# A change to a kernel

A Trainium2 kernel in raw Bass. Each change is traced through the code before it is run; then its result is given, and at the end why.

## The inputs

From the reference program:

~~~python
D_MODEL = 1024
BATCH = 1
SEQ = 512
DEPTH = 2
DEC_BATCH = 1
DEC_SEQ = 32
PAST_LEN = 256
CHUNK = 64
D_MIX = D_MODEL
D_POOL = D_MIX // 4
POOL_WINDOWS = (2, 4, 8, 16)
POOL_GROUP = D_POOL // len(POOL_WINDOWS)
POOL_HIST = max(POOL_WINDOWS) - 1
D_CONF = (D_MIX - D_POOL) // 2
CONF_WIDTH = 31
D_SC = D_MIX - D_POOL - D_CONF
SC_WIDTH = 3
D_IN = D_POOL + 2 * D_CONF + 3 * D_SC
PEER_HEADS = 8
PEER_NKEYS = 128
PEER_EXPERTS = PEER_NKEYS * PEER_NKEYS
PEER_TOPK = 16
PEER_DKEY = 128
PEER_DHALF = PEER_DKEY // 2
PEER_BLOCK = 128
EPS = 1e-6
kernel_name = 'hybrid_pool_conformer_shortconv_peer_step'
_drawn_inputs = setup_inputs
def setup_inputs(seed: int = 0) -> dict:
    key = jax.random.key(seed)
    ks = jax.random.split(key, 24)
    def nrm(k, shape, scale):
        return jax.random.normal(k, shape, jnp.float32) * scale
    return {
        'x_prompt': nrm(ks[0], (BATCH, SEQ, D_MODEL), 1.0),
        'x_sample': nrm(ks[1], (DEC_BATCH, DEC_SEQ, D_MODEL), 1.0),
        'state_pool': nrm(ks[2], (DEPTH, DEC_BATCH, POOL_HIST, D_POOL), 1.0),
        'state_dwconv': nrm(ks[3], (DEPTH, DEC_BATCH, CONF_WIDTH - 1, D_CONF), 0.5),
        'state_shortconv': nrm(ks[4], (DEPTH, DEC_BATCH, SC_WIDTH - 1, D_SC), 1.0),
        'g_mix': 1.0 + nrm(ks[5], (DEPTH, D_MODEL), 0.02),
        'w_in': nrm(ks[6], (DEPTH, D_MODEL, D_IN), D_MODEL ** -0.5),
        'w_pool': nrm(ks[7], (DEPTH, len(POOL_WINDOWS), POOL_GROUP, POOL_GROUP), POOL_GROUP ** -0.5),
        'pool_scale': 1.0 + nrm(ks[8], (DEPTH, D_POOL), 0.02),
        'w_dw': nrm(ks[9], (DEPTH, CONF_WIDTH, D_CONF), CONF_WIDTH ** -0.5),
        'b_dw': nrm(ks[10], (DEPTH, D_CONF), 0.02),
        'ln_g': 1.0 + nrm(ks[11], (DEPTH, D_CONF), 0.02),
        'ln_b': nrm(ks[12], (DEPTH, D_CONF), 0.02),
        'w_sc': nrm(ks[13], (DEPTH, SC_WIDTH, D_SC), SC_WIDTH ** -0.5),
        'w_out': nrm(ks[14], (DEPTH, D_MIX, D_MODEL), D_MIX ** -0.5),
        'g_ffn': 1.0 + nrm(ks[15], (DEPTH, D_MODEL), 0.02),
        'w_q': nrm(ks[16], (DEPTH, D_MODEL, PEER_HEADS * PEER_DKEY), D_MODEL ** -0.5),
        'sub_keys': nrm(ks[17], (DEPTH, PEER_HEADS, 2, PEER_NKEYS, PEER_DHALF), PEER_DHALF ** -0.5),
        'expert_u': nrm(ks[18], (DEPTH, PEER_EXPERTS, D_MODEL), D_MODEL ** -0.5),
        'expert_v': nrm(ks[19], (DEPTH, PEER_EXPERTS, D_MODEL), PEER_HEADS ** -0.5),
        'g_final': 1.0 + nrm(ks[20], (D_MODEL,), 0.02),
    }
def setup_inputs(seed=0):
    import zlib
    import numpy as np
    out = dict(_drawn_inputs(seed))
    spreads = {}
    factors = {'ln_b': 2.804, 'g_final': 2.953}
    for name, (base, spread) in spreads.items():
        noise = np.random.default_rng([zlib.crc32(name.encode()), seed]).standard_normal(out[name].shape)
        drawn = base * np.exp(spread * noise) if base else spread * noise
        out[name] = __import__('jax').numpy.asarray(drawn.astype(out[name].dtype))
    for name, factor in factors.items():
        out[name] = (out[name] * factor).astype(out[name].dtype)
    return out
~~~

## The kernel

This version passes the check below. Parts that the changes do not touch are left out, as marked.

~~~python
import math
from contextlib import ExitStack
import concourse.bass as bass
from concourse import mybir
ALU = mybir.AluOpType
ACT = mybir.ActivationFunctionType
AX = mybir.AxisListType
F32 = mybir.dt.float32
U32 = mybir.dt.uint32
I32 = mybir.dt.int32
P = 128
RING = 13
GROUP = 8
TICKS = 42
EPS = 1e-6
LOWEST = -3.0e38
NORM, NORM_ROWS, TURN_X, HT_SET, PROJ_A, PROJ_B, GATE_SIGMOID, HISTORY, GLU = 0, 1, 2, 3, 4, 6, 6, 6, 7
CONV, PROJ_C, KEEP_B, POOLING, TURN_B, POOL_MIX, SH_COPY, POOL_KEEP, SHORT, MEAN, CENTRE = 8, 8, 9, 9, 10, 10, 11, 11, 12, 12, 13
OUT_A, OUT_B, SQUARE, VAR, SCALE, SILU, REPEAT, OUT_C, STATES, X1 = 13, 14, 14, 15, 16, 17, 18, 18, 19, 19
# ... lines 20 to 42 stand in the diff
          6: [(0, 25, 5, 56, 84), (25, 35, 5, 84, 128)], 7: [(0, 36, 6, 0, 128), (37, 42, 7, 0, 14)],
# ... lines 44 to 51 left out
def build(nc, A, O):
    DEPTH, D = A["g_mix"].shape
    SEQ, LS = A["x_prompt"].shape[1], A["x_sample"].shape[1]
    DP, DC, DSC = A["state_pool"].shape[3], A["state_dwconv"].shape[3], A["state_shortconv"].shape[3]
    HP, HC, HS = A["state_pool"].shape[2], A["state_dwconv"].shape[2], A["state_shortconv"].shape[2]
    NE = A["expert_u"].shape[1]
    HEADS, NK, DH = A["sub_keys"].shape[1], A["sub_keys"].shape[3], A["sub_keys"].shape[4]
    TOPK = 16
    KPICK = HEADS * TOPK
# ... lines 61 to 65 left out
    ITEMS = len(ORDER)
    COPIES = P // LS
    SPICK = KPICK // COPIES
    HALVES = 2 * GROUP
    assert (CP, CC, CS, DC8, KPICK, NK, DH, COPIES, SPICK) == (2, 3, 3, 8, 128, 128, 64, 4, 32)
    assert sorted(ORDER) == [(l, k) for l in range(DEPTH) for k in range(TILES)]
    def layer(m):
        return ORDER[m][0]
# ... lines 74 to 77 left out
    def width(m):
        return LS if is_sample(m) else P
# ... lines 80 to 84 left out
        return sum(outputs_state(i) for i in range(m + 1))
    def samples(m):
        return sum(is_sample(i) for i in range(m + 1))
    def pairs(m):
# ... lines 89 to 94 stand in the diff
        return 2 * m + 3 + q
# ... lines 96 to 99 left out
    def share(weight, t0, t1, lo, hi, tick):
        if not t0 <= tick < t1:
            return range(0)
        whole = sum(weight[t0:t1])
        return range(*(lo + math.floor((hi - lo) * sum(weight[t0:t]) / whole + 1e-9) for t in (tick, tick + 1)))
# ... lines 105 to 122 stand in the diff
        engine.wait_ge(s_row[AT[key] % RING], 16 * (AT[key] // RING + 1))
    def done(engine, key):
        engine.wait_ge(s_free[AT[key] % RING], AT[key] // RING + 1)
    def last_u(n):
        return "u", n, picks(n) - 1
# ... lines 128 to 134 stand in the diff
        return 4 if is_sample(v) else 1
# ... lines 136 to 138 left out
    def groups_at(n, tick):
        after = v_at(n, tick + 1) if tick + 1 < TICKS else v_at(n + 1, 0)
# ... lines 141 to 147 stand in the diff
        return [(i, v) for i, (what, v, _, at) in enumerate(X_PLAN) if at == (n, tick) and what != "norm"]
# ... lines 149 to 159 left out
    with ExitStack() as ctx:
# ... lines 161 to 164 left out
        def sem(name):
            return ctx.enter_context(nc.semaphore(name))
# ... lines 167 to 170 left out
        rows = sb("rows", [P, RING, D])
        xb = sb("x_mix", [P, D])
        x_out = sb("x_out", [P, D])
# ... lines 174 to 180 left out
        strip = sb("strip", [P, (HALVES + 1) * LS])
        coefT = sb("coefT", [P, 2, P])
        ids = sb("ids", [P, KPICK], U32)
        idsT = sb("idsT", [P, 2, P], U32)
        gates = sb("gates", [P, KPICK])
        dots = sb("dots", [P, KPICK])
        coef = gates
        idf = [gates] + [dots] * (ITEMS - 1)
        best = sb("best", [P, KPICK])
        ident = sb("ident", [P, P])
# ... lines 191 to 218 left out
        tv = work[:, 1024:1088].rearrange("p (h q k) -> p h q k", h=2, q=2)
        ti = work[:, 1088:1152].bitcast(U32).rearrange("p (h q k) -> p h q k", h=2, q=2)
        tif = work[:, 1152:1216].rearrange("p (h q k) -> p h q k", h=2, q=2)
        bj = work[:, 1216:1248].bitcast(U32).rearrange("p (h k) -> p h k", h=2)
# ... lines 223 to 229 stand in the diff
        p_u, p_val, p_gate = tri(psB[:, 0:256]), tri(psB[:, 256:640]), tri(psB[:, 640:1024])
        p_sh, p_sb = tri(psA[:, 0:384]), tri(psA[:, 384:768])
        p_sc01, p_sc2 = tri(psA[:, 768:1024]), tri(psB[:, 896:1024])
        p_conv = tri(psB[:, 0:384])
# ... lines 234 to 242 stand in the diff
            return range(TAPS * (tick - CONV), min(TAPS * (tick - CONV + 1), HC + 1))
# ... lines 244 to 265 left out
        s_k1st = sem("second_keys_stored")
# ... lines 267 to 273 left out
        s_pC = sem("third_projection_made")
# ... lines 275 to 280 stand in the diff
        s_x = sem("x_loaded")
# ... lines 282 to 317 left out
        s_e = sem("gate_logits")
        s_exp = sem("gate_exp")
        s_ids = sem("ids_ready")
        s_idf = sem("expert_numbers_made")
        s_iT = sem("expert_numbers_turned")
        s_idsT = sem("turned_ids_ready")
        s_row = [sem(f"row_landed_{j}") for j in range(RING)]
        s_free = [sem(f"row_done_{j}") for j in range(RING)]
        s_gelu = sem("gelu_done")
        s_coef = sem("coefficients_made")
        s_cturn = sem("coefficients_turned")
        s_cT = sem("turned_coefficients_kept")
        s_strip = sem("coefficients_laid_out")
# ... lines 331 to 335 left out
        dve_step = sem("dve_step")
# ... lines 337 to 352 left out
        def _(sp):
# ... lines 354 to 383 left out
            def load_x(m):
# ... lines 385 to 391 left out
                for q in range(loads(m)):
                    n = width(m)
# ... lines 394 to 400 stand in the diff
            def store_states(m):
                l, o = layer(m), "sample" if is_sample(m) else "prompt"
# ... lines 403 to 406 left out
            def mixer(m, tick):
                if tick == 0 and is_sample(m):
                    load_states(m)
                if tick == STD2 and outputs_state(m):
                    store_states(m)
                if tick == X1:
                    sp.wait_ge(s_x1, m + 1)
                    sp.dma_start(x_mid[rows_of(m), :], xb[0:width(m), :]).then_inc(s_xst, 16)
                if tick == LOAD_X and m + 1 < ITEMS:
                    load_x(m + 1)
                if tick == LOAD_X and m == 0:
                    sp.wait_ge(s_k1, 1)
                    sp.dma_start(keys_1, x_out[:, :]).then_inc(s_k1st, 16)
# ... lines 420 to 422 left out
            def edges(n, tick):
                for i, v in loads_at(n, tick):
                    if i:
# ... lines 426 to 431 stand in the diff
                for i, v in sums_at(n, tick):
                    if X_PLAN[i][0] == "sum":
# ... lines 434 to 436 left out
                for i, v in norms_at(n, tick):
                    sp.wait_ge(s_fin, NORMS.index(v) + 1)
                    k = ORDER[v][1]
                    dst = O["y_sample"][0] if is_sample(v) else O["y_prompt"][0, k * P:(k + 1) * P, :]
# ... lines 441 to 478 left out
            sp.wait_ge(s_nso, 48 * state_count(ITEMS - 1))
            sp.wait_ge(s_xst, 16 * ITEMS)
        @block.gpsimd
        def _(pool):
            nc.gpsimd.memset(w_pool[:, :, :], 0.0).then_inc(s_wpz, 1)
            nc.gpsimd.memset(ident[:, :], 0.0).then_inc(s_const, 1)
            nc.gpsimd.iota(iota_i[:, :], pattern=[[1, TOPK]], base=0, channel_multiplier=0).then_inc(s_const, 1)
# ... lines 486 to 488 left out
            for at, (kind, m, i) in enumerate(FETCHES):
                j = at % RING
                if kind == "u":
                    if i % SPICK == 0:
# ... lines 493 to 502 stand in the diff
                if at >= RING:
                    pool.wait_ge(s_free[j], at // RING)
# ... lines 505 to 508 left out
        def _(act):
            steps = [0]
            def step(ins):
                ins.then_inc(act_step, 1)
                steps[0] += 1
            def settle():
                act.wait_ge(act_step, steps[0])
            def rms_std(src, junk, out, n, done):
                step(nc.scalar.activation(junk, src, ACT.Square, accum_out=stat[0:n, out:out + 1]))
                settle()
                nc.scalar.activation(stat[0:n, out + 1:out + 2], stat[0:n, out:out + 1], ACT.Sqrt,
                                     bias=eps[0:n, :], scale=1.0 / D).then_inc(done, 1)
            def norm_rows(m, col, inverted, done):
# ... lines 522 to 524 left out
                nc.scalar.activation(xn, xb[:, :], ACT.Copy, scale=stat[:, col + 1:col + 2]).then_inc(done, 1)
            def keep_keys():
                act.wait_ge(s_ktT, 1)
                nc.scalar.copy(keys[:, :, :].rearrange("p h n -> p (h n)"), acc[:, :]).then_inc(s_kset, 1)
                nc.scalar.copy(x_out[:, :], psH[:, :]).then_inc(s_k1, 1)
            def mixer(m, tick):
                l = layer(m)
                L = width(m)
# ... lines 533 to 544 stand in the diff
                    nc.scalar.activation(sig[:, :, 0:L], p_gate[:, :, 0:L], ACT.Sigmoid).then_inc(s_sig, 1)
                if tick == KEEP_B and m:
                    act.wait_ge(s_pC, m + 1)
                    nc.scalar.copy(hT[:, :, :], tri(psA[:, :])).then_inc(s_pBc, 1)
                if tick == (SH_COPY if m else KEEP_B):
# ... lines 550 to 553 left out
                    nc.scalar.copy(shc[:, :, 0:L], p_sh[:, :, 0:L]).then_inc(s_sh, 1)
                if tick == POOL_KEEP:
# ... lines 556 to 560 left out
                    act.sem_inc(s_yp, 1)
# ... lines 562 to 568 left out
                if tick == SILU:
# ... lines 570 to 574 left out
                    act.sem_inc(s_yb, 1)
# ... lines 576 to 580 left out
                if tick == SCORES:
# ... lines 582 to 585 left out
                    for q in range(2):
                        cols = slice(512 * q, 512 * q + 512)
                        nc.scalar.copy(xb[:, cols], psB[:, cols]).then_inc(s_qt, 1)
                    for q in range(2):
                        act.wait_ge(s_qtT, turned(m, q))
# ... lines 591 to 612 stand in the diff
                nc.scalar.copy(dst, src).then_inc(s_strip, 1)
# ... lines 614 to 620 left out
            def first_products():
# ... lines 622 to 627 left out
                act.sem_inc(s_p2, 1)
            def first_queries():
                for pair in range(HEADS // 2):
                    act.wait_ge(s_qry, pair + 1)
# ... lines 632 to 638 left out
            for tick in range(SCORES):
                mixer(0, tick)
                if tick == GATE_SIGMOID:
                    first_products()
# ... lines 643 to 651 stand in the diff
                        keep_coefficients(v)
                    for i, v in norms_at(n, tick):
                        final_std(i, v)
# ... lines 655 to 661 stand in the diff
                return nc.tensor.transpose(out, in_, ident[0:n, 0:n])
            def turn_tile(m, out, in_):
                if not is_sample(m):
                    return turn(out[:, 0:P], in_[:, :])
                for q in range(COPIES):
# ... lines 667 to 672 stand in the diff
                for l in range(DEPTH):
# ... lines 674 to 705 left out
            def mixer(m, tick):
# ... lines 707 to 714 left out
                if tick == TURN_X:
                    pe.wait_ge(s_xn, m + 1)
                    for c in range(DC8):
                        last = turn(psA[:, c * P:(c + 1) * P], xn[:, c * P:(c + 1) * P])
# ... lines 719 to 724 stand in the diff
                    for k in range(4 * (tick - PROJ_A), 4 * (tick - PROJ_A) + 4):
# ... lines 726 to 731 left out
                    if tick == PROJ_A + 1:
# ... lines 733 to 735 left out
                        for c in range(DC8):
                            last = turn(psB[:, c * P:(c + 1) * P], upper[:, c * P:(c + 1) * P])
                        last.then_inc(s_pA, 1)
# ... lines 739 to 744 stand in the diff
                            nc.tensor.matmul(psA[:, half:half + 512], hT[:, k, :], w_in[:, k, D + half:D + half + 512],
# ... lines 746 to 791 left out
                if tick == OUT_C:
# ... lines 793 to 804 left out
                    yield
# ... lines 806 to 811 stand in the diff
                        last = turn(psB[:, c * P:(c + 1) * P], xn[:, c * P:(c + 1) * P])
# ... lines 813 to 825 left out
                if tick == SCORES:
# ... lines 827 to 836 left out
                    for q, dst, made in ((0, psB, s_sc), (1, psA, s_sc2)):
                        yield
                        pe.wait_ge(s_qT, copied(m, q))
                        for h in range(4 * q, 4 * q + 4):
                            for half in range(2):
# ... lines 842 to 845 left out
                                last = nc.tensor.matmul(to[t, o:o + NK], qT[r, h, t], keys[r, h, :],
# ... lines 847 to 863 stand in the diff
                    at = AT["v", v, i]
# ... lines 865 to 878 stand in the diff
# ... lines 879 to 949 left out
# ... lines 950 to 965 stand in the diff
                                add_tokens(tokens[:some])
# ... lines 967 to 970 left out
        def _(dve):
            steps = [0]
            def step(ins):
                ins.then_inc(dve_step, 1)
                steps[0] += 1
            def settle(back=0):
                if steps[0] > back:
                    dve.wait_ge(dve_step, steps[0] - back)
            def chain(ins):
                step(ins)
                settle()
# ... lines 982 to 1093 left out
            def top16(some):
                back = len(some) - 1
                n = 512 // len(some)
                rest = [left[:, i * n:i * n + values.shape[-1]] for i, (values, _, _) in enumerate(some)]
                for values, out_v, _ in some:
                    step(nc.vector.max(out_v[:, 0:8], values))
                for values, out_v, out_i in some:
                    settle(back)
                    step(nc.vector.max_index(out_i[:, 0:8], out_v[:, 0:8], values))
                yield
                for (values, out_v, _), r in zip(some, rest):
                    step(nc.vector.match_replace(r, out_v[:, 0:8], values, LOWEST))
                yield
                for (_, out_v, _), r in zip(some, rest):
                    settle(back)
                    step(nc.vector.max(out_v[:, 8:16], r))
                for (_, out_v, out_i), r in zip(some, rest):
                    settle(back)
                    step(nc.vector.max_index(out_i[:, 8:16], out_v[:, 8:16], r))
                settle()
            def top_keys(m, pair):
                q = pair // 2
                src = psA if q else psB
                some = [(h, half) for h in range(2) for half in range(2)]
# ... lines 1118 to 1128 stand in the diff
                for h in range(2):
                    step(nc.vector.tensor_tensor(
                        cand[:, h, :, :], tv[:, h, 0, :].unsqueeze(2).to_broadcast([P, TOPK, TOPK]),
                        tv[:, h, 1, :].unsqueeze(1).to_broadcast([P, TOPK, TOPK]), ALU.add))
                settle()
                yield from top16([(cand[:, h, :, :].rearrange("p a b -> p (a b)"),
                        best[:, (2 * pair + h) * TOPK:(2 * pair + h + 1) * TOPK], bj[:, h, :])
                       for h in range(2)])
            def experts(m, pair):
                step(nc.vector.tensor_scalar(ab[:, 0, :, :], bj[:, :, :], 4, None, ALU.logical_shift_right))
                step(nc.vector.tensor_scalar(ab[:, 1, :, :], bj[:, :, :], TOPK - 1, None, ALU.bitwise_and))
                settle()
                chain(nc.vector.tensor_copy(abf[:, :, :, :], ab[:, :, :, :]))
                for half in range(2):
                    step(nc.vector.tensor_tensor(
                        onehot[half], abf[:, half, :, :].unsqueeze(3).to_broadcast([P, 2, TOPK, TOPK]),
                        iota_f[:, 0:TOPK].unsqueeze(1).unsqueeze(1).to_broadcast([P, 2, TOPK, TOPK]), ALU.is_equal))
                yield
                for half in range(2):
                    settle(1)
                    step(nc.vector.tensor_tensor(
                        onehot[half], onehot[half],
                        tif[:, :, half, :].unsqueeze(2).to_broadcast([P, 2, TOPK, TOPK]), ALU.mult))
                yield
                for half in range(2):
                    settle(1)
                    step(nc.vector.tensor_reduce(ij[:, half, :, :], onehot[half], AX.X, ALU.add))
                settle()
                o = 2 * pair * TOPK
                chain(nc.vector.scalar_tensor_tensor(
# ... lines 1159 to 1172 stand in the diff
                dve.sem_inc(s_e, 1)
# ... lines 1174 to 1194 stand in the diff
                    dve.wait_ge(s_std1, m + 1)
                    invert_std(0).then_inc(s_inv1, 1)
                if tick == HT_SET:
                    if is_sample(m):
# ... lines 1199 to 1204 left out
                        dve.sem_inc(s_hist, 1)
                        yield
                    dve.wait_ge(s_t1, m + 1)
                    scale_turned(psA, l, 0).then_inc(s_hT, 1)
# ... lines 1209 to 1251 left out
                if tick == STATES and outputs_state(m):
# ... lines 1253 to 1257 left out
                    dve.sem_inc(s_nsc, 1)
                if tick == X1:
                    dve.wait_ge(s_mix, m + 1)
                    nc.vector.tensor_tensor(xb[:, :], psA[:, :], xb[:, :], ALU.add).then_inc(s_x1, 1)
# ... lines 1262 to 1264 left out
                if tick == HT2_SET:
                    dve.wait_ge(s_t2, m + 1)
                    scale_turned(psB, l, DC8).then_inc(s_hT2, 1)
                if ROUTE <= tick < FINISH:
                    pair, stage = divmod(tick - ROUTE, 3)
# ... lines 1270 to 1273 left out
                if tick == FINISH + 1:
# ... lines 1275 to 1284 stand in the diff
                if r == 0:
                    dve.wait_ge(s_h, n + 1)
                landed(dve, ("u", n, r))
                nc.vector.tensor_tensor_reduce(rows[:, j, :], rows[:, j, :], psH[:, :], 1.0, 0.0,
                                               ALU.mult, ALU.add, dots[:, r:r + 1]).then_inc(s_free[j], 1)
            def take_sums(i, v):
# ... lines 1291 to 1293 left out
                nc.vector.tensor_tensor(x_out[0:n, :], acc[0:n, :], x_out[0:n, :], ALU.add).then_inc(s_yend, 1)
            def final_norm(v):
# ... lines 1296 to 1299 left out
                nc.vector.scalar_tensor_tensor(out=x_out[0:n, :], in0=x_out[0:n, :], scalar=stat[0:n, col + 1:col + 2],
                                               in1=xb[0:n, :], op0=ALU.mult, op1=ALU.mult).then_inc(s_fin, 1)
# ... lines 1302 to 1310 left out
            channels()
# ... lines 1312 to 1322 stand in the diff
                        take_sums(i, v)
                    for v in ended(n, tick, WEIGH):
# ... lines 1325 to 1331 stand in the diff
                                take_row(n, picked.pop(0)[2])
# ... lines 1333 to 1339 left out
def kernel(**inputs):
# ... lines 1341 to 1346 left out
    for name in _INS:
        a = _np.ascontiguousarray(inputs[name])
        arrays[f"in_{name}"] = a
        ins[name] = nc.dram_tensor(f"in_{name}", a.shape, _mybir.dt.from_np(a.dtype), kind="ExternalInput").ap()
# ... lines 1351 to 1353 left out
    for _ in range(2):
# ... lines 1355 to 1361 left out
~~~

## The check

Each version is built for the chip and then run in the instruction-level simulator with its race detector on. The run must end, and the outputs must be finite and agree with the reference within bounds. A version can fail by a data race, a semaphore race, a deadlock, NaN or inf, wrong values, a read of memory that it has not written, or a refusal by the build. The simulator fills memory that was never written with NaN and refuses most reads of bytes that still belong to an earlier tile.

## Change 1, to the kernel above

~~~diff
--- before.py
+++ after.py
@@ -20,23 +20,24 @@
 STD2, NORM2, TURN_X1, HT2_SET, QUERY, SCORES, ROUTE, FINISH, LOAD_X = 20, 21, 22, 23, 24, 26, 27, 39, 28
 TURN_H = 40
 CONV_TICKS = 4
-EARLY = {ROUTE + 5: (0, 12), ROUTE + 8: (12, 24)}
-TAKEN = 24
+QUARTERS = 4
+GELU_AT = (4, 6, 14, 25)
+U_QUARTERS = [8] * 4 + [16] * 2 + [5, 5, 2, 2, 2, 2, 7, 7] + [4] + [3] * 8 + [2, 2]
+V_QUARTERS = [0] * 5 + [32] + [0] + [4, 6, 6, 6, 6, 2, 2] + [0] + [1, 1, 1, 2, 1, 1, 1, 1, 1, 2, 3, 3] + [2] * 4 + [3] * 10 + [0]
+PARKED = 3
 ORDER = [(0, 0), (0, 1), (0, 2), (0, 3), (0, 4), (1, 0), (1, 1), (1, 4), (1, 2), (1, 3)]
 U_WEIGHT = [0, 5, 5, 6, 7, 7, 7, 7] + [0] * 34
 U_LONG = [0, 6, 6, 7, 7, 8, 7, 8, 0, 0, 0, 0, 1, 6, 6] + [5] * 9 + [7, 7] + [0] * 16
 V_WEIGHT = [4, 3, 3, 2, 3, 3, 3, 3, 6, 7, 7, 7, 6] + [2] * 11 + [3, 3, 3, 5] + [5] * 11 + [3, 3, 3]
-V_FIRST = [0] * 8 + [11, 17, 12, 12, 8, 5, 5, 3, 3, 3, 8, 3, 3, 3, 3, 3, 11, 11, 4] + [9] * 12 + [0, 0, 1]
 V_ALONE = [2, 2, 2, 2, 3, 3, 3, 3, 7, 8, 7, 7, 5, 2, 3, 2, 3, 2, 4, 2, 2, 2, 2, 2, 6, 6, 2] + [4] * 8 + [2, 0, 4, 4, 2, 2, 2]
 V_LATE = [3, 3, 3, 5] + [5] * 10 + [3, 3, 3]
 V_CONV = [1] * 8 + [6] * 4 + [0] * 13 + V_LATE
 V_SHORT = [0.5] * 8 + [6] * 4 + [0] * 13 + V_LATE
 V_LIGHT = [1] * 8 + [4] * 4 + [0.5] * 13 + V_LATE
-V_OWN = {0: V_FIRST, 1: V_CONV, 3: V_LIGHT, 4: V_ALONE, 5: V_SHORT, 6: V_LIGHT, 7: V_ALONE, 8: V_SHORT}
-U_END = [8, 26, 26, 26, 8, 26, 26, 8, 26, 26]
+V_OWN = {0: V_QUARTERS, 1: V_CONV, 3: V_LIGHT, 4: V_ALONE, 5: V_SHORT, 6: V_LIGHT, 7: V_ALONE, 8: V_SHORT}
+U_END = [25, 26, 26, 26, 8, 26, 26, 8, 26, 26]
 GELU, WEIGH, TURN = 0, 1, 2
-AT_ONCE = {GELU: 0, WEIGH: 0, TURN: 1}
-V_PLAN = {0: [(10, 42, 0, 0, 96)], 1: [(0, 25, 0, 96, 128), (29, 42, 1, 0, 56)],
+V_PLAN = {0: [(0, 42, 0, 0, sum(V_QUARTERS))], 1: [(0, 25, 0, sum(V_QUARTERS), 128), (29, 42, 1, 0, 56)],
           2: [(0, 25, 1, 56, 128), (29, 42, 2, 0, 56)],
           3: [(0, 25, 2, 56, 84), (25, 35, 2, 84, 128)], 4: [(0, 36, 3, 0, 128), (37, 42, 4, 0, 14)],
           5: [(1, 14, 4, 14, 32), (29, 42, 5, 0, 56)],
@@ -89,6 +90,14 @@
         return 1 if is_sample(m) else HEADS // 2
     def routed(m, pair):
         return sum(pairs(i) for i in range(m)) + pair + 1
+    def parts(m):
+        return range(QUARTERS) if m == 0 else range(1)
+    def upto(m, part=None):
+        if m == 0:
+            return QUARTERS if part is None else part + 1
+        return QUARTERS + m
+    def columns(m, part):
+        return slice(SPICK * part, SPICK * (part + 1)) if m == 0 else slice(0, picks(m))
     def queried(m):
         return m + HEADS // 2
     def copied(m, q):
@@ -105,18 +114,21 @@
     def picks(n):
         return SPICK if is_sample(n) else KPICK
     def u_at(n, tick):
+        if n == 0:
+            return [("u", 0, r) for r in range(sum(U_QUARTERS[:tick]), sum(U_QUARTERS[:tick + 1]))]
         return [("u", n, r) for r in share(U_LONG if U_END[n] > 8 else U_WEIGHT, 0, U_END[n], 0, picks(n), tick)] if 0 <= n < ITEMS else []
-    def taken_at(n, tick):
-        if n:
-            return u_at(n, tick)
-        return [("u", 0, r) for r in share(U_WEIGHT, 0, U_END[0], TAKEN, KPICK, tick)]
     def v_at(n, tick):
         weight = V_OWN.get(n, V_WEIGHT)
         return [("v", v, i) for t0, t1, v, lo, hi in V_PLAN.get(n, ()) for i in share(weight, t0, t1, lo, hi, tick)]
     def merged(some, others):
         both = [((i + 0.5) / len(part), p, key) for p, part in enumerate((some, others)) for i, key in enumerate(part)]
         return [key for _, _, key in sorted(both)]
-    FETCHES = [key for n in range(ITEMS + 1) for tick in range(TICKS) for key in merged(u_at(n, tick), v_at(n, tick))]
+    def opening():
+        first, second = ([key for tick in ticks for key in u_at(0, tick)] for ticks in (range(4), range(4, 6)))
+        some = [key for tick in range(6) for key in v_at(0, tick)]
+        return first[:-PARKED - 1] + merged(first[-PARKED - 1:], some[:PARKED]) + merged(second, some[PARKED:])
+    FETCHES = opening() + [key for n in range(ITEMS + 1) for tick in range(0 if n else 6, TICKS)
+                           for key in merged(u_at(n, tick), v_at(n, tick))]
     AT = {key: i for i, key in enumerate(FETCHES)}
     assert len(AT) == sum(picks(v) + width(v) for v in range(ITEMS))
     def landed(engine, key):
@@ -128,7 +140,10 @@
     def last_v(v):
         return "v", v, width(v) - 1
     def place(v, i):
-        return i % 4, i // 4
+        return i % 4, i % 32 // 4 if v == 0 else i // 4
+    def index_column(v, i):
+        a, b = place(v, i)
+        return SPICK * (i // LS) + 8 * a + b if v == 0 else per_band(v) * a + b
     def per_band(v):
         return width(v) // 4
     def bands(v):
@@ -141,7 +156,9 @@
         return [(v, i // GROUP) for _, v, i in after if i % GROUP == 0]
     assert [g for n in range(ITEMS + 1) for tick in range(TICKS) for g in groups_at(n, tick)] == GROUPS
     def ended(n, tick, ago):
-        return [n] if n < ITEMS and tick == U_END[n] + (ago if n else AT_ONCE[ago]) else []
+        return [n] if 0 < n < ITEMS and tick == U_END[n] + ago else []
+    def weighed_at(n, tick):
+        return [p for p, at in enumerate(GELU_AT) if (n, tick) == (0, at)]
     def loads_at(n, tick):
         return [(i, v) for i, (_, v, at, _) in enumerate(X_PLAN) if at == (n, tick)]
     def sums_at(n, tick):
@@ -223,7 +240,10 @@
         ab = work[:, 1248:1312].bitcast(U32).rearrange("p (q h k) -> p q h k", q=2, h=2)
         abf = work[:, 1312:1376].rearrange("p (q h k) -> p q h k", q=2, h=2)
         ij = work[:, 1376:1440].rearrange("p (q h k) -> p q h k", q=2, h=2)
-        laid = strip[:, LS - 1:LS - 1 + HALVES * LS].rearrange("p (s o) -> p s o", o=LS)[:, :, 0]
+        def laid_off(q):
+            turn, o = divmod(LS - 1 + q, LS)
+            return strip[:, LS * turn:LS * (turn + HALVES)].rearrange("p (s o) -> p s o", o=LS)[:, :, o]
+        laid = laid_off(0)
         psA, psB, psH, acc = ps("psA"), ps("psB"), ps("psH"), ps("acc")
         def tri(ap):
             return ap.rearrange("p (c t) -> p c t", t=P)
@@ -234,9 +254,12 @@
         p_mean, p_var = psB[:, 0:128], psB[:, 128:256]
         p_ya = tri(psB[:, 512:768])
         q0 = [tri(ps[:, o:o + 256]) for ps in (psB, psH) for o in (0, 512)]
-        def scores0(pair, h, half):
+        def scores0(pair, h, half, kept=False):
             o = 512 * half + 256 * (pair == 3) + NK * h
-            return (psA, acc, psB, psB)[pair][:, o:o + NK]
+            return (psA, acc, x_out if kept else psB, x_out if kept else psB)[pair][:, o:o + NK]
+        ids_turned = [tri(psA[:, :])[:, 0, 0:LS], tri(acc[:, :])[:, 0, 0:LS], tri(psA[:, :])[:, 0, 0:LS],
+                      tri(psA[:, :])[:, 0, LS:2 * LS]]
+        coef_turned = [acc[:, 512:512 + LS], psA[:, 512:512 + LS], psB[:, 768:768 + LS], psH[:, 0:LS]]
         p_u0, p_c2 = tri(psH[:, 0:256]), acc[:, 512:640]
         TAPS = HC // CONV_TICKS + 1
         def taps_of(tick):
@@ -275,6 +298,7 @@
         s_mix = sem("x_projected_out")
         s_qry = sem("queries_made")
         s_sc2 = sem("last_scores_made")
+        s_sck = sem("first_tile_last_scores_kept")
         s_hst = sem("states_loaded")
         s_hstT = sem("states_turned")
         s_hist = sem("histories_set")
@@ -394,7 +418,7 @@
                     sp.dma_start(xb[q * n:(q + 1) * n, :], x_source(m)).then_inc(s_x, 16)
             def load_states(m):
                 l = layer(m)
-                sp.wait_ge(s_idsT, m)
+                sp.wait_ge(s_idsT, upto(m - 1))
                 sp.dma_start(upper[0:HP, 0:DP], A["state_pool"][l, 0]).then_inc(s_hst, 16)
                 sp.dma_start(upper[0:HC, DP:DP + DC], A["state_dwconv"][l, 0]).then_inc(s_hst, 16)
                 sp.dma_start(upper[0:HS, DP + DC:D], A["state_shortconv"][l, 0]).then_inc(s_hst, 16)
@@ -426,6 +450,7 @@
                         sp.wait_ge(s_xost, moved(i))
                     else:
                         sp.wait_ge(s_k1st, 16)
+                        sp.wait_ge(s_ids, routed(0, QUARTERS - 1))
                     sp.wait_ge(s_xst, 16 * (v + 1))
                     for chip, dram in banded(v, x_mid[rows_of(v), :]):
                         sp.dma_start(chip, dram).then_inc(s_xo, 16)
@@ -493,10 +518,11 @@
                         pool.wait_ge(s_ids, routed(m, i // SPICK))
                     table, index = eu, ids[:, i:i + 1]
                 else:
-                    if i == 0:
-                        pool.wait_ge(s_idsT, m + 1)
-                    a, b = place(m, i)
-                    t = per_band(m) * a + b
+                    if m == 0 and i % LS == 0:
+                        pool.wait_ge(s_idsT, upto(0, i // LS))
+                    elif i == 0:
+                        pool.wait_ge(s_idsT, upto(m))
+                    t = index_column(m, i)
                     table, index = ev, idsT[:, m % 2, t:t + 1]
                 if at == RING - 1:
                     pool.wait_ge(s_sc2, 1)
@@ -533,12 +559,14 @@
                 if tick == NORM:
                     act.wait_ge(s_x, x_loads(m))
                     if m:
-                        act.wait_ge(s_idsT, m)
+                        act.wait_ge(s_idsT, upto(m - 1, 0))
                     rms_std(xb[:, :], psA[:, :], 0, P, s_std1)
                 if tick == NORM_ROWS:
                     norm_rows(m, 0, s_inv1, s_xn)
                 if tick == PROJ_A + 1 and m:
                     act.wait_ge(s_pAt, m)
+                    if m == 1:
+                        act.wait_ge(s_ids, routed(0, QUARTERS - 1))
                     nc.scalar.copy(upper, psB[:, :]).then_inc(s_pAc, 1)
                 if tick == GATE_SIGMOID:
                     act.wait_ge(s_pA, m + 1)
@@ -591,22 +619,47 @@
                         nc.scalar.copy(qT[:, 4 * q:4 * q + 4, :], tri(psA[:, 512 * q:512 * q + 512]))\
                             .then_inc(s_qT, 1)
                 if tick == FINISH:
-                    act.wait_ge(s_e, m + 1)
-                    logit = best[:, 0:picks(m)]
-                    nc.scalar.activation(logit, logit, ACT.Exp).then_inc(s_exp, 1)
-            def gelu_of(n):
-                done(act, last_u(n))
-                cols = picks(n)
-                nc.scalar.activation(dots[:, 0:cols], dots[:, 0:cols], ACT.Gelu).then_inc(s_gelu, 1)
+                    exponents(m, 0)
+            def exponents(m, part):
+                act.wait_ge(s_e, upto(m, part))
+                logit = best[:, columns(m, part)]
+                nc.scalar.activation(logit, logit, ACT.Exp).then_inc(s_exp, 1)
+            def gelu_of(n, part=0):
+                cols = columns(n, part)
+                done(act, ("u", n, cols.stop - 1))
+                nc.scalar.activation(dots[:, cols], dots[:, cols], ACT.Gelu).then_inc(s_gelu, 1)
             def keep_coefficients(n):
-                act.wait_ge(s_cturn, n + 1)
+                act.wait_ge(s_cturn, upto(n))
                 nc.scalar.copy(coefT[:, n % 2, 0:width(n)], psH[:, 0:width(n)]).then_inc(s_cT, 1)
+            def keep_quarter(part):
+                act.wait_ge(s_cturn, upto(0, part))
+                nc.scalar.copy(coefT[:, 0, LS * part:LS * (part + 1)], coef_turned[part]).then_inc(s_cT, 1)
+            def keep_scores():
+                act.wait_ge(s_sc2, 1)
+                act.wait_ge(s_k1st, 16)
+                nc.scalar.copy(x_out[:, :], psB[:, :]).then_inc(s_sck, 1)
+            def lay_out_quarter(g):
+                part, g4 = divmod(g, LS // GROUP)
+                act.wait_ge(s_cT, upto(0, part))
+                if g >= 2:
+                    done(act, ("v", 0, GROUP * (g - 1) - 1))
+                for q in range(COPIES):
+                    r = slice(q * LS, (q + 1) * LS)
+                    dst = laid_off(q)[r, g % 2 * GROUP:(g % 2 + 1) * GROUP].rearrange("p (b a) -> p b a", a=4)
+                    src = coefT[r, 0, LS * part:LS * (part + 1)].rearrange("p (a b) -> p b a", a=4)
+                    step(nc.scalar.copy(dst, src[:, 2 * g4:2 * g4 + 2, :]))
+                settle()
+                act.sem_inc(s_strip, 1)
             def lay_out(v, g):
                 k = GROUPS.index((v, g))
-                act.wait_ge(s_cT, v + 1)
+                act.wait_ge(s_cT, upto(v))
                 if k >= 2:
                     u, before = GROUPS[k - 2]
                     done(act, ("v", u, GROUP * (before + 1) - 1))
+                if v == 1 and g < 2:
+                    for q in range(1, COPIES):
+                        step(nc.scalar.copy(laid_off(q)[:, k % 2 * GROUP:(k % 2 + 1) * GROUP], strip[:, 0:GROUP]))
+                    settle()
                 dst, src = laid[:, k % 2 * GROUP:(k % 2 + 1) * GROUP], coefT[:, v % 2, 0:width(v)]
                 dst = dst.rearrange("p (b a) -> p b a", a=4)
                 src = src.rearrange("p (a b) -> p b a", a=4)[:, g * GROUP // 4:(g + 1) * GROUP // 4, :]
@@ -643,9 +696,18 @@
                 if tick == NORM2:
                     keep_keys()
             first_queries()
-            mixer(0, FINISH)
+            keep_scores()
+            exponents(0, 0)
             for n in range(ITEMS + 2):
                 for tick in range(TICKS):
+                    if (n, tick) == (0, 3):
+                        exponents(0, 1)
+                    if (n, tick) == (0, 5):
+                        exponents(0, 2)
+                        exponents(0, 3)
+                    for part in weighed_at(n, tick):
+                        gelu_of(0, part)
+                        keep_quarter(part)
                     for v in ended(n, tick, GELU):
                         gelu_of(v)
                     for v in ended(n, tick, TURN):
@@ -655,7 +717,10 @@
                     if n + 1 < ITEMS:
                         mixer(n + 1, tick)
                     for v, g in groups_at(n, tick):
-                        lay_out(v, g)
+                        if v:
+                            lay_out(v, g)
+                        else:
+                            lay_out_quarter(g)
         @block.tensor
         def _(pe):
             def turn(out, in_, n=P):
@@ -667,6 +732,18 @@
                     r = slice(q * LS, (q + 1) * LS)
                     last = nc.tensor.matmul(out[r, 0:LS], in_[r, 0:SPICK], ident[r, r], start=True, stop=True)
                 return last
+            def turn_quarter(out, in_, part):
+                for q in range(COPIES):
+                    last = nc.tensor.matmul(out[q * LS:(q + 1) * LS, :], in_[:, SPICK * part:SPICK * (part + 1)],
+                                            ident[:, :].rearrange("p (j q) -> p q j", q=COPIES)[:, q, :],
+                                            start=True, stop=True)
+                return last
+            def turn_quarter_ids(part):
+                pe.wait_ge(s_idf, upto(0, part))
+                turn_quarter(ids_turned[part], idf[0], part).then_inc(s_iT, 1)
+            def turn_quarter_coefficients(part):
+                pe.wait_ge(s_coef, upto(0, part))
+                turn_quarter(coef_turned[part], coef, part).then_inc(s_cturn, 1)
             def params():
                 pe.wait_ge(s_const, 3)
                 pe.wait_ge(s_gn, 16 * 3 * DEPTH)
@@ -719,6 +796,8 @@
                     last.then_inc(s_t1, 1)
                 if tick == PROJ_A:
                     pe.wait_ge(s_hT, m + 1)
+                    if m == 1:
+                        pe.wait_ge(s_sck, 1)
                     if is_sample(m):
                         pe.wait_ge(s_hist, samples(m))
                 if tick in (PROJ_A, PROJ_A + 1):
@@ -739,6 +818,9 @@
                 if m == 0 and tick in (PROJ_B, PROJ_B + 1):
                     for k in range(4 * (tick - PROJ_B), 4 * (tick - PROJ_B) + 4):
                         last = project(m, psA, D, k)
+                if m == 1 and tick == PROJ_B:
+                    pe.wait_ge(s_idsT, QUARTERS)
+                    pe.wait_ge(s_cT, upto(0, 1))
                 if m and tick in (PROJ_B, PROJ_B + 1):
                     for k in range(4 * (tick - PROJ_B), 4 * (tick - PROJ_B) + 4):
                         for half in (0, 512):
@@ -806,6 +888,8 @@
                     project_out(m, 4, False, True)
                 if tick == TURN_X1:
                     pe.wait_ge(s_xn2, m + 1)
+                    if m == 1:
+                        pe.wait_ge(s_cT, upto(0, 2))
                     if outputs_state(m):
                         pe.wait_ge(s_nsc, state_count(m))
                     for c in range(DC8):
@@ -847,17 +931,17 @@
                                                         start=True, stop=True)
                         last.then_inc(made, 1)
                 if tick == FINISH:
-                    pe.wait_ge(s_idf, m + 1)
+                    pe.wait_ge(s_idf, upto(m))
                     turn_tile(m, psA, idf[m]).then_inc(s_iT, 1)
             def turn_h(n):
                 if n:
-                    pe.wait_ge(s_cT, n)
+                    pe.wait_ge(s_cT, upto(n - 1))
                 pe.wait_ge(s_hT2, n + 1)
                 for c in range(DC8):
                     last = turn(psH[:, c * P:(c + 1) * P], hT[:, c, :])
                 last.then_inc(s_h, 1)
             def turn_coefficients(n):
-                pe.wait_ge(s_coef, n + 1)
+                pe.wait_ge(s_coef, upto(n))
                 turn_tile(n, psH, coef).then_inc(s_cturn, 1)
             def add_tokens(some):
                 for _, v, i in some:
@@ -865,14 +949,17 @@
                     k = GROUPS.index((v, i // GROUP))
                     if i == 0 and v:
                         pe.wait_ge(s_yend, v)
+                    if i == 0 and v == 0:
+                        pe.wait_ge(s_idsT, upto(0, 1))
                     if i % GROUP == 0:
                         pe.wait_ge(s_strip, k + 1)
                     landed(pe, ("v", v, i))
                     a, b = place(v, i)
-                    first = (k % 2 * GROUP + i % GROUP + 1) * LS - 1 - b
+                    first = (k % 2 * GROUP + i % GROUP + 1) * LS - 1 - (b if v else QUARTERS * b)
+                    start, stop = b == 0 and i < LS, i + 4 >= width(v)
                     for half in (0, 512):
                         last = nc.tensor.matmul(acc[LS * a:LS * (a + 1), half:half + 512], strip[:, first:first + LS],
-                                                rows[:, at % RING, half:half + 512], start=b == 0, stop=b == per_band(v) - 1,
+                                                rows[:, at % RING, half:half + 512], start=start, stop=stop,
                                                 skip_group_check=True)
                     last.then_inc(s_free[at % RING], 1)
             def first_projection():
@@ -950,16 +1037,23 @@
             for _ in mixer(0, TURN_X1):
                 pass
             first_queries()
-            for _ in mixer(0, FINISH):
-                pass
+            turn_quarter_ids(0)
             for n in range(ITEMS + 1):
                 for tick in range(TICKS):
+                    if (n, tick) == (0, 5):
+                        turn_quarter_ids(1)
+                    if (n, tick) == (0, 6):
+                        turn_quarter_ids(2)
+                        turn_quarter_ids(3)
+                    for part in range(QUARTERS):
+                        if (n, tick) == (0, GELU_AT[part] + (part == 0)):
+                            turn_quarter_coefficients(part)
                     for v in ended(n, tick, TURN):
                         turn_coefficients(v)
                     if tick == TURN_H and n + 1 < ITEMS:
                         turn_h(n + 1)
                     tokens = v_at(n, tick)
-                    some = 2 if u_at(n, tick) else 4
+                    some = 8 if (n, tick) == (0, 5) else 2 if u_at(n, tick) else 4
                     if n + 1 < ITEMS:
                         for _ in mixer(n + 1, tick):
                             if tokens:
@@ -1118,11 +1212,11 @@
                 if m == 0 and pair < 2:
                     dve.wait_ge(s_sc, pair + 1)
                 elif m == 0:
-                    dve.wait_ge(s_sc2, 1)
+                    dve.wait_ge(s_sck, 1)
                 elif pair == 0:
                     dve.wait_ge(s_sc, m + 2)
                     dve.wait_ge(s_sc2, m + 1)
-                yield from top16([(src[:, o:o + NK] if m else scores0(pair, h, half), tv[:, h, half, :], ti[:, h, half, :])
+                yield from top16([(src[:, o:o + NK] if m else scores0(pair, h, half, True), tv[:, h, half, :], ti[:, h, half, :])
                                   for h, half in some for o in (512 * half + NK * (2 * (pair % 2) + h),)])
                 chain(nc.vector.tensor_copy(tif[:, :, :, :], ti[:, :, :, :]))
             def top_sums(m, pair):
@@ -1159,14 +1253,15 @@
                     out=idf[m][:, o:o + 2 * TOPK], in0=ij[:, 0, :, :].rearrange("p h k -> p (h k)"),
                     scalar=float(NK), in1=ij[:, 1, :, :].rearrange("p h k -> p (h k)"),
                     op0=ALU.mult, op1=ALU.add))
-                if pair == pairs(m) - 1:
+                if m == 0 or pair == pairs(m) - 1:
                     dve.sem_inc(s_idf, 1)
                 chain(nc.vector.tensor_scalar(ids[:, o:o + SPICK], idf[m][:, o:o + SPICK],
                                               float(layer(m) * NE), None, ALU.add))
                 dve.sem_inc(s_ids, 1)
-            def logits(m):
-                heads = 2 * pairs(m)
-                b3 = best[:, 0:picks(m)].rearrange("p (h k) -> p h k", k=TOPK)
+            def logits(m, part=0):
+                cols = columns(m, part)
+                heads = (cols.stop - cols.start) // TOPK
+                b3 = best[:, cols].rearrange("p (h k) -> p h k", k=TOPK)
                 chain(nc.vector.tensor_copy(hsum[:, 0:heads], b3[:, :, 0]))
                 chain(nc.vector.tensor_tensor(b3, b3, hsum[:, 0:heads].unsqueeze(2).to_broadcast([P, heads, TOPK]),
                                               ALU.subtract))
@@ -1174,21 +1269,62 @@
             def turned_ids(m):
                 if m >= 2:
                     done(dve, last_v(m - 2))
-                dve.wait_ge(s_iT, m + 1)
+                dve.wait_ge(s_iT, upto(m))
                 chain(nc.vector.tensor_scalar(idsT[:, m % 2, 0:width(m)], psA[:, 0:width(m)], float(layer(m) * NE),
                                               None, ALU.add))
                 dve.sem_inc(s_idsT, 1)
-            def softmax(m):
-                heads = 2 * pairs(m)
-                b3 = best[:, 0:picks(m)].rearrange("p (h k) -> p h k", k=TOPK)
-                g3 = gates[:, 0:picks(m)].rearrange("p (h k) -> p h k", k=TOPK)
-                dve.wait_ge(s_exp, m + 1)
+            def turned_quarter(part):
+                dve.wait_ge(s_iT, upto(0, part))
+                chain(nc.vector.tensor_scalar(idsT[:, 0, LS * part:LS * (part + 1)], ids_turned[part],
+                                              float(layer(0) * NE), None, ALU.add))
+                dve.sem_inc(s_idsT, 1)
+            def softmax(m, part=0):
+                cols = columns(m, part)
+                heads = (cols.stop - cols.start) // TOPK
+                b3 = best[:, cols].rearrange("p (h k) -> p h k", k=TOPK)
+                g3 = gates[:, cols].rearrange("p (h k) -> p h k", k=TOPK)
+                dve.wait_ge(s_exp, upto(m, part))
                 if m:
-                    dve.wait_ge(s_cturn, m)
+                    dve.wait_ge(s_cturn, upto(m - 1))
                 chain(nc.vector.tensor_reduce(hsum[:, 0:heads], b3, AX.X, ALU.add))
                 chain(nc.vector.reciprocal(hsum[:, 0:heads], hsum[:, 0:heads]))
                 chain(nc.vector.tensor_tensor(g3, b3, hsum[:, 0:heads].unsqueeze(2).to_broadcast([P, heads, TOPK]),
                                               ALU.mult))
+            def first_routing(tick):
+                if tick == 0:
+                    turned_quarter(0)
+                    softmax(0, 0)
+                    yield from top_keys(0, 1)
+                if tick == 1:
+                    yield from top_sums(0, 1)
+                if tick == 2:
+                    yield from experts(0, 1)
+                    logits(0, 1)
+                if tick in (4, 5):
+                    pair = tick - 2
+                    if pair == 2:
+                        yield
+                        yield
+                        weigh(0, 0)
+                        turned_quarter(1)
+                        softmax(0, 1)
+                        yield
+                    yield from top_keys(0, pair)
+                    yield
+                    yield from top_sums(0, pair)
+                    yield
+                    yield from experts(0, pair)
+                    logits(0, pair)
+                if tick == 6:
+                    weigh(0, 1)
+                    for part in (2, 3):
+                        turned_quarter(part)
+                        softmax(0, part)
+                        yield
+                for part in (2, 3):
+                    if tick == GELU_AT[part]:
+                        yield
+                        weigh(0, part)
             def mixer(m, tick):
                 l, L = layer(m), width(m)
                 if tick == NORM_ROWS:
@@ -1275,10 +1411,10 @@
                     turned_ids(m)
                 if tick == FINISH + 2:
                     softmax(m)
-            def weigh(n):
-                cols = picks(n)
-                dve.wait_ge(s_gelu, n + 1)
-                nc.vector.tensor_tensor(coef[:, 0:cols], dots[:, 0:cols], gates[:, 0:cols], ALU.mult)\
+            def weigh(n, part=0):
+                cols = columns(n, part)
+                dve.wait_ge(s_gelu, upto(n, part))
+                nc.vector.tensor_tensor(coef[:, cols], dots[:, cols], gates[:, cols], ALU.mult)\
                     .then_inc(s_coef, 1)
             def take_row(n, r):
                 j = AT["u", n, r] % RING
@@ -1312,11 +1448,10 @@
             for tick in (CONV, HISTORY, CONV + 1, CONV + 2, SHORT, CONV + 3):
                 for _ in mixer(0, tick):
                     pass
-            for tick in range(CENTRE, TICKS):
+            for tick in range(CENTRE, ROUTE + 3):
                 for _ in mixer(0, tick):
                     pass
-                for r in range(*EARLY.get(tick, (0, 0))):
-                    take_row(0, r)
+            logits(0, 0)
             for n in range(ITEMS + 2):
                 for tick in range(TICKS):
                     for i, v in sums_at(n, tick):
@@ -1325,7 +1460,11 @@
                         weigh(v)
                     for i, v in norms_at(n, tick):
                         final_norm(v)
-                    picked = taken_at(n, tick)
+                    picked = u_at(n, tick)
+                    if n == 0:
+                        for _ in first_routing(tick):
+                            if picked:
+                                take_row(n, picked.pop(0)[2])
                     if n + 1 < ITEMS:
                         for _ in mixer(n + 1, tick):
                             if picked:
~~~

### Trace

**Step 1, the hunks in order.**
- Tables: `U_QUARTERS`, `V_QUARTERS`, `GELU_AT`, `PARKED`, `V_PLAN[0]`, `V_PLAN[1]` and `U_END[0]` change. Tile 0 now goes through in four quarters of 32 picks.
- `parts/upto/columns` renumber s_e, s_exp, s_gelu, s_coef, s_cturn, s_cT, s_idf, s_iT and s_idsT.
- `opening()` reorders the first fetches of the 13-slot ring. `place` and `index_column` change idsT columns.
- `laid_off` adds strip columns. `ids_turned` uses psA, acc, psA, psA; `coef_turned` uses acc, psA, psB, psH. x_out keeps scores (s_sck).
- SP and Pool waits are renumbered, and x_out's load gains an s_ids wait.
- ACT: exponents, GELU, coefficient copies and strip layout by quarter, plus strip clearing for v == 1.
- PE: `turn_quarter*`, waits at PROJ_A, PROJ_B and TURN_X1, new offsets and start/stop in `add_tokens`.
- DVE: `first_routing`, `turned_quarter`, and softmax, logits and weigh by part.

**Step 2, counts.** U_QUARTERS sums to 32 (ticks 0-3), 32 (4-5), 32 (6-13), 32 (14-24), with length 25. The GELU ticks 4, 6, 14, 25 each follow their quarter. V_QUARTERS has length 42: 32 at tick 5, 32 over ticks 7-13, then 18+8+30 = 56, so 120 in all, and tile 1's plan carries 120 to 128. Quarter 2 starts at tick 15 and quarter 3 at tick 33, after their coefficient turns.

**Step 3, does the quarter layout compute the same sum?** `turn_quarter` writes row 32q+k, column j, from token 4j+q, pick k. For i = 37: part 1, a = 1, b = 1, idsT column 32+8+1 = 41, so j = 9 and tokens are 36..39, which is band 1, rows 4..7. The strip holds q at 31+q+32s, and the window starts at 32s+31-4b, so it lands on row 4b+q = 4..7. At b = 7 the window starts at 32s+3, beyond the previous slot's residue at 32s..32s+2. The highest layout column is 34+480 = 514, inside 544. The start flag falls only on i = 0..3, one per quadrant, and stop on i = 124..127. The mapping holds.

**Step 4, do strip residues reach tile 1?** Its windows begin at 32s+31-b, down to 32s at b = 31, so they would include them. `if v == 1 and g < 2` copies `strip[:, 0:GROUP]`, columns 0..7, which no layout writes, over q = 1..3 for both parities. k = 16 clears slots 0-7 while group 15 may still read; its lowest column is 259 and the highest cleared is 258. Disjoint.

**Step 5, semaphore numbering.** After tile 0 each renumbered semaphore stands at 4, and tile 1 waits for `upto(1)` = 5. s_idf increments four times through `if m == 0 or ...`; s_e comes from four `logits`; s_cT from four `keep_quarter`. NORM for m = 1 waits s_idsT ≥ 1, and only quarter 0 has used psA by then. The counts agree.

**Step 6, can the opening deadlock?** The order is 28 u rows, then u28 v0 u29 v1 u30 v2 u31 at 28..34, then alternating from 35. Position 42 needs v0 (29) freed. DVE at tick 4 takes u32 (35) and u33 (37), then `weigh(0, 0)` waits on GELU, which needs u31 at 34. That row is fetchable, since 21 is freed. PE reaches tick 5 after PROJ_A; s_hT ≥ 2 comes from DVE tick 3 and s_sck from before the loop. It turns ids 1 and coefficients 0. DVE gets s_iT ≥ 2, ACT gets s_cturn ≥ 1 and lays out groups 0 and 1, and PE frees v0. Groups 2 and 3 wait for v7 and v15, which PE's eight-token calls free. ACT's tick-5 wait for the last routing comes after all four layouts. Whether PE's tick 5 yields before its s_pAc wait stands in omitted lines 726 to 735. No cycle shows.

**Step 7, buffers reused early.** x_out receives psB after `s_k1st`; its later load waits s_ids ≥ 4, after the last `top_keys`. gates serves as idf[0], but softmax of a part follows s_iT for that part. dots is reused as idf[1] from tick 29, and `weigh(0, 3)` is at tick 25. The aliasing of left, cand and upper is in lines 191 to 218 and that of xn in lines 174 to 180, which are left out; the added ACT wait before `copy(upper, ...)` covers upper.

**Step 8, turned coefficients by PSUM bank.** Part 0 is in acc bank 1, read before any token matmul through s_strip. Part 1 is in psA bank 1; PROJ_B waits `upto(0, 1)`. Part 2 is in psB bank 1; TURN_X1 waits `upto(0, 2)`. Part 3 is in psH, turned after s_coef ≥ 4 and hence after u127; `turn_h(1)` waits s_cT ≥ 4. Printed uses are closed.

**Step 9, turned ids by bank.** Part 0 has psA bank 0 to itself until NORM's wait. Part 1 has acc bank 0, and the first token waits s_idsT ≥ 2. Parts 2 and 3 are `psA[:, 0:32]` and `psA[:, 32:64]`: same bank 0, all four quadrants. PE issues at (0, 6):
`turn_quarter_ids(2)`
`turn_quarter_ids(3)`
Part 2 increments s_iT to 3. Part 3 waits only `s_idf ≥ 4`, already given by DVE's tick 5. DVE's `turned_quarter(2)` waits s_iT ≥ 3 and reads psA bank 0. Does anything hold that read until part 3's matmuls complete? `weigh(0, 1)` before it waits s_gelu ≥ 2, which ACT raises after u63 and its tick-5 copy; that copy needs s_pAt from PE's tick 5, not tick 6. The wait s_iT ≥ 4 comes only with `turned_quarter(3)`. PE does not wait s_idsT ≥ 3 between the two turns either. So PE writes columns 32..63 while DVE may read columns 0..31 of the same bank and quadrants, with no order between them.

**Step 10, does this count?** The bytes are disjoint, but the Trainium skill's PSUM page says that a TensorE write and a VectorE read on one bank × quadrant collide even at disjoint columns, and that guarding must be by bank. Timing may hide it if DVE reaches the read late, since PE first waits for eight transposes. An ordering-based detector does not need the overlap to occur.

**Step 11, weighing.** Arithmetic, counts and the ring hold on the printed lines. The one open place is the psA bank 0 pair of step 9, a possible bank conflict that depends on schedule or on how the detector judges order. Next in risk is the unseen aliasing of the routing scratch with tile 1's mixer, which would also be a race. The forecast is a data race through the PSUM bank, with a pass quite possible.

Verdict before the run: it fails with a data race (chance of passing: 46 in 100).

### Result

The version failed with a data race.

~~~text
PsumBankConflict: PSUM bank conflict (core 0): DVE READ(psA) and the earlier PE WRITE(psA) both use PSUM bank 0, partitions 0-31, and nothing orders them: the earlier instruction is PE instruction #432 and engine DVE is only synchronized with PE instructions through #431.
Prior Instruction I-10656 :  PE Matmult wait:S[expert_numbers_made]>=4 out=[dt.float32@psA_set+32:[[1024, 32], [1, 32]]] in=[dt.float32@ident_set:[[128, 128], [4, 32]], dt.float32@gates_set+96:[[128, 128], [1, 32]]] start_tensor_calc=True stop_tensor_calc=True tile_size=(128, 32) tile_position=(0, 0) 
Current Instruction I-16414 : DVE TensorScalarPtr wait:S[expert_numbers_turned]>=3 out=[dt.uint32@idsT_set+64:[[256, 128], [1, 32]]] in=[dt.float32@psA_set:[[1024, 128], [1, 32]], 0] op0=AluOpType.add reverse0=False op1=AluOpType.bypass reverse1=False apply_transpose=False is_tensor_scalar_addr=False is_scalar_tensor_tensor=False is_tensor_tensor_scan=False negate_second_output=False  update:S[dve_step]++1
~~~

## Trying a fix

Step 9 found this fault. PE instruction #432 is the first part 3 matmul (`s_idf` >= 4, psA+32); the DVE read waits only `expert_numbers_turned` >= 3, so it knows PE through #431. Parts 2 and 3 share bank 0; the read of part 2 must wait for both turns.

~~~diff
--- before.py
+++ after.py
@@ -1275,5 +1275,5 @@
                 dve.sem_inc(s_idsT, 1)
             def turned_quarter(part):
-                dve.wait_ge(s_iT, upto(0, part))
+                dve.wait_ge(s_iT, upto(0, part if part < 2 else QUARTERS - 1))
                 chain(nc.vector.tensor_scalar(idsT[:, 0, LS * part:LS * (part + 1)], ids_turned[part],
                                               float(layer(0) * NE), None, ALU.add))
~~~

DVE now reads bank 0 only after `s_iT` reaches 4, past every part 3 matmul. PE makes both turns from `s_idf` values given at DVE's tick 5, so no cycle arises, and PROJ_B still waits for all four `s_idsT` increments. The other quarter turns lie in banks closed by printed waits. The remaining risk is a later fault that the early stop hid, perhaps in scratch aliased by left-out lines; a pass is more likely than not. Chance of passing: 70 in 100.

The patched version passed the check.

The pass confirms that the missing order was the whole obstacle under this check; the patched version was not run on a chip. The patch cures the fault and gives up the overlap of DVE's quarter 2 read with PE's quarter 3 turn. The forecast's "from `s_idf` values given at DVE's tick 5" is half wrong: `experts(0, 2)` gives the third at tick 4, and only the fourth comes at tick 5. Its "DVE now reads bank 0 only after `s_iT` reaches 4" holds for parts 2 and 3; part 0, also in psA bank 0, is still read at 1, before PE writes there again. Its "closed by printed waits" covers printed uses only: most of what PE writes between the part 2 coefficient turn into psB at tick 14 and `TURN_X1` stands in left-out lines 746 to 804.

## Why change 1 failed

The rule is in the Trainium skill's PSUM page: a TensorE write and a VectorE read in one bank × quadrant collide even on disjoint columns. Before the change, `turn_tile` raised `s_iT` once per tile, after its last matmul, so DVE read no turned ids while part of the same turn was still to be written.

By that page, where the two accesses overlap in time, a run on a chip ends with error 1004, and colliding reads mostly return wrong data.

The trace in hindsight. Step 9 decided it, and step 10 gave the right rule. The result settles step 11's doubt about the detector: missing order between the two accesses was enough to be reported.

Step 6 is false in "then alternating from 35": `merged` gets 32 u keys and 29 v keys, and u42 and u43 stand next to each other. Its deadlock argument does not depend on this. Step 4 is false in "its lowest column is 259": group 15 has b = 6 in slots 8 to 11 and b = 7 in slots 12 to 15, so its lowest window starts at 288 - 1 - 24 = 263. That is still above 258, so the ranges stay disjoint.

Step 9's "that copy needs s_pAt from PE's tick 5" rests on left-out lines, and step 10's reason why timing may hide the overlap does not support it: the eight transposes come at PE's tick 5, before both turns, so they hold back part 2 and part 3 alike. The scratch aliasing left open in steps 7 and 11 stands in unprinted lines; the patched version leaves it unchanged, and its run reported no race there.

To carry over. When a PSUM handoff is split into parts, check for each partial semaphore value whether any later matmul of the producer that is not ordered after the read released by that value writes the same bank and quadrant, even at other columns.
